# A change to a kernel

A Trainium2 kernel in raw Bass. Each change is traced through the code before it is run; then its result is given, and at the end why.

## The inputs

From the reference program:

~~~python
D_MODEL = 1024
BATCH = 1
SEQ = 512
DEPTH = 2
A_WIDTH = D_MODEL // 2
A_GROUPS = 4
A_GROUP_DIM = A_WIDTH // A_GROUPS
A_CHUNK = 128
HEAD_DIM = 64
B_HEADS = (D_MODEL // 2) // HEAD_DIM
B_KV_HEADS = 2
B_HPG = B_HEADS // B_KV_HEADS
B_WIDTH = B_HEADS * HEAD_DIM
KV_WIDTH = B_KV_HEADS * HEAD_DIM
N_BRANCH = 3
L_CMP = 32
STRIDE_CMP = 16
L_SEL = 64
N_SEL = 16
WINDOW = 256
QBLK = 128
SPLIT_SIZES = (A_WIDTH, A_WIDTH, B_WIDTH, KV_WIDTH, KV_WIDTH, KV_WIDTH, KV_WIDTH, KV_WIDTH, KV_WIDTH, B_HEADS * N_BRANCH)
IN_WIDTH = sum(SPLIT_SIZES)
POOL_WINDOWS = (2, 4, 8, 16)
POOL_GROUPS = 4
POOL_GROUP_DIM = D_MODEL // POOL_GROUPS
N_EXPERT_GROUPS = 4
EXPERTS_PER_GROUP = 8
D_EXPERT = 256
TOP_K_EXPERTS = 2
N_EVEN = (DEPTH + 1) // 2
N_ODD = DEPTH // 2
EPS = 1e-6
NEG_INF = -1e30
FORCE_SCORE = 1e4
kernel_name = 'hybrid_gmlp_nsa_pool_hmoe'
_drawn_inputs = setup_inputs
def setup_inputs(seed: int = 0) -> dict:
    key = jax.random.key(seed)
    keys = iter(jax.random.split(key, 32))
    def nrm(shape, scale):
        return jax.random.normal(next(keys), shape, jnp.float32) * scale
    def gain(shape, noise=0.05):
        return 1.0 + noise * jax.random.normal(next(keys), shape, jnp.float32)
    E, O, L = N_EVEN, N_ODD, DEPTH
    NG, EPG, F = N_EXPERT_GROUPS, EXPERTS_PER_GROUP, D_EXPERT
    return {
        'x': nrm((BATCH, SEQ, D_MODEL), 1.0),
        'mix_norm_even': gain((E, D_MODEL)),
        'w_in': nrm((E, D_MODEL, IN_WIDTH), D_MODEL ** -0.5),
        'a_v_gain': gain((E, A_GROUPS, A_GROUP_DIM)),
        'a_w_s': nrm((E, A_GROUPS, A_CHUNK, A_CHUNK), 0.5 * A_CHUNK ** -0.5),
        'a_b_s': gain((E, A_GROUPS, A_CHUNK), 0.1),
        'q_gain': gain((E, HEAD_DIM)),
        'k_gain': gain((E, N_BRANCH, HEAD_DIM)),
        'cmp_pe': nrm((E, L_CMP, HEAD_DIM), 0.5),
        'w_cmp_k': nrm((E, L_CMP, HEAD_DIM, HEAD_DIM), (L_CMP * HEAD_DIM) ** -0.5),
        'w_cmp_v': nrm((E, L_CMP, HEAD_DIM, HEAD_DIM), (L_CMP * HEAD_DIM) ** -0.5),
        'w_out': nrm((E, D_MODEL, D_MODEL), D_MODEL ** -0.5),
        'mix_norm_odd': gain((O, D_MODEL)),
        'w_pool': nrm((O, POOL_GROUPS, POOL_GROUP_DIM, POOL_GROUP_DIM), POOL_GROUP_DIM ** -0.5),
        'b_pool': nrm((O, POOL_GROUPS, POOL_GROUP_DIM), 0.01),
        'pool_scale': gain((O, D_MODEL), 0.1),
        'ffn_norm': gain((L, D_MODEL)),
        'w_router_group': nrm((L, D_MODEL, NG), D_MODEL ** -0.5),
        'b_router_group': nrm((L, NG), 0.01),
        'w_router_expert': nrm((L, D_MODEL, NG, EPG), D_MODEL ** -0.5),
        'b_router_expert': nrm((L, NG, EPG), 0.01),
        'w_exp_gate': nrm((L, NG, EPG, D_MODEL, F), D_MODEL ** -0.5),
        'w_exp_up': nrm((L, NG, EPG, D_MODEL, F), D_MODEL ** -0.5),
        'w_exp_down': nrm((L, NG, EPG, F, D_MODEL), F ** -0.5),
    }
def setup_inputs(seed=0):
    import zlib
    import numpy as np
    out = dict(_drawn_inputs(seed))
    spreads = {}
    factors = {'a_v_gain': 3.126,
     'k_gain': 3.462,
     'b_pool': 4.148,
     'b_router_group': 3.554,
     'b_router_expert': 2.988}
    for name, (base, spread) in spreads.items():
        noise = np.random.default_rng([zlib.crc32(name.encode()), seed]).standard_normal(out[name].shape)
        drawn = base * np.exp(spread * noise) if base else spread * noise
        out[name] = __import__('jax').numpy.asarray(drawn.astype(out[name].dtype))
    for name, factor in factors.items():
        out[name] = (out[name] * factor).astype(out[name].dtype)
    return out
~~~

## The kernel

This version passes the check below. Parts that the changes do not touch are left out, as marked.

~~~python
import concourse.bass as bass
from concourse import mybir
from contextlib import ExitStack
F32 = mybir.dt.float32
BF16 = mybir.dt.bfloat16
I32 = mybir.dt.int32
ALU = mybir.AluOpType
ACT = mybir.ActivationFunctionType
AX = mybir.AxisListType.X
P = 128
D = 1024
SEQ = 512
NB = SEQ // P
KD = D // P
NEG = -1e30
EPS = 1e-6
HD = 64
# ... lines 18 to 28 left out
def build(nc, t):
    ctx = ExitStack()
    with ctx:
        def sb(name, cols, dt=F32, parts=P):
            return ctx.enter_context(nc.sbuf_tensor(name, [parts, cols], dt))
        def sem(name):
            return ctx.enter_context(nc.semaphore(name))
        def sems(name, n):
            return [sem(f"{name}{i}") for i in range(n)]
        X = sb("x_rows", NB * D)
        NORM = sb("norm", 2 * NB * D)
        TMP = sb("tmp", 6144)
        W0 = sb("w_pair0", 12288)
        W1 = sb("w_pair1", 12288)
        R = sb("rest", 8192)
# ... lines 44 to 56 left out
        mix = sb("mix_small", 712)
        small = mix[:, 0:256]
        pair_mix = mix[:, 0:512]
        cmp_add = small[:, 0:128]
        cmp_01 = small[:, 128:256]
        nmax = mix[:, 256:320]
        psum_row = mix[:, 320:384]
        coef = mix[:, 384:448]
        gains = sb("gains", 4 * KD)
        r_bias = sb("r_bias", LAYERS * 36)
        w_r = sb("w_r", KD * 36)
# ... lines 68 to 70 left out
        kc_gain = mix[:, 256:320]
        pe = mix[:, 320:352]
# ... lines 73 to 75 left out
        hsq = mix[:, 352:400]
        hstd = mix[:, 400:448]
        hrstd = mix[:, 448:496]
        vsq = mix[:, 496:512]
        vstd = mix[:, 512:528]
        vrstd = mix[:, 528:544]
        minus_rstd = vrstd[:, 0:NB]
        gate = mix[:, 544:640]
        cmax = mix[:, 640:672]
        csum = mix[:, 672:704]
        csq = mix[:, 704:708]
        early_out = mix[:, 708:712]
        weight = TMP[:, 5888:5896]
        gather_at = TMP[:, 5896:5896 + PAIRS].bitcast(I32)
        scatter_at = TMP[:, 5928:5928 + PAIRS].bitcast(I32)
        far_weight = TMP[:, 5952:5960]
        last_weight = TMP[:, 5960:5968]
# ... lines 93 to 97 left out
        def bank(i):
            return ps[i // 2][:, i % 2, :]
        norm_dram = nc.dram_tensor("norm_rows", [SEQ, D], F32).ap()
        out_dram = nc.dram_tensor("expert_rows", [2 * SEQ, D], F32).ap()
        x3 = X[:, :].rearrange("p (b d) -> p b d", b=NB)
        xs = NORM[:, 0:4096].rearrange("p (b d) -> p b d", b=NB)
        xT = NORM[:, 4096:8192].rearrange("p (k t) -> p k t", k=KD)
        pooled = NORM[:, 4096:8192].rearrange("p (b k t) -> p b k t", b=NB, k=KD)
        YL = NORM[:, :].rearrange("p (k b d) -> p k b d", k=2, b=NB)
        wcmp = NORM[:, 0:4096].rearrange("p (w l e) -> p w l e", w=2, l=32)
        win = [W1[:, i * 4096:(i + 1) * 4096] for i in range(2)]
# ... lines 109 to 115 stand in the diff
        squares = TMP[:, 4096:6144]
        cmp_in = [TMP[:, 4096 + 1024 * i:5120 + 1024 * i].rearrange("p (l n) -> p l n", l=32) for i in range(2)]
        v_cmp = TMP[:, 4096:4608].rearrange("p (i g d) -> p i g d", i=4, g=2)
        zero_w = TMP[:, 4896:4928].bitcast(BF16)
        kcn = TMP[:, 4608:4736]
        kcsq = TMP[:, 4736:4800]
        kcT = TMP[:, 4864:4896]
        q = R[:, 0:2048].rearrange("p (b c) -> p b c", b=NB)
        qT = NORM[:, 0:2048].rearrange("p (i t) -> p i t", i=4)
        kT = R[:, 4096:5120].rearrange("p (r t) -> p r t", r=2)
        rawT = R[:, 5120:6144].rearrange("p (r t) -> p r t", r=2)
        v_gain = W1[:, 11776:12288]
        pT = R[:, 6144:8192].rearrange("p (u a h t) -> p u a h t", u=2, a=4, h=2)
        squares2 = R[:, 6144:7168]
        v_squares = R[:, 2048:4096].rearrange("p (b c) -> p b c", b=NB)
        sc = NORM[:, 2048:3072].rearrange("p (b h n) -> p b h n", b=NB, h=NH)
        scT = NORM[:, 3072:4096].rearrange("p (g t) -> p g t", g=2)
        pcT = R[:, 5120:6144].rearrange("p (j t) -> p j t", j=8)
        xg = [TMP[:, s * 1024:(s + 1) * 1024] for s in range(2)]
        xgT = TMP[:, 2048:3072].rearrange("p (k t) -> p k t", k=KD)
        sg = TMP[:, 3072:3328]
        hid = TMP[:, 3328:3584]
        hidT = TMP[:, 3584:3840].rearrange("p (j t) -> p j t", j=2)
        rx = [x.rearrange("p (k t) -> p k t", k=KD) for x in xg]
        dump = TMP[:, 3840:4864]
        ys = [TMP[:, 3840 + s * 1024:4864 + s * 1024] for s in range(2)]
        gu = [w.rearrange("p (a m n) -> p a m n", a=2, m=2) for w in (W0[:, 0:8192], W1[:, 0:8192], NORM[:, :])]
        dn = [w.rearrange("p (a n) -> p a n", a=2) for w in (W0[:, 8192:12288], W1[:, 8192:12288], R[:, 0:4096])]
        w_pool = R[:, 4096:6144].rearrange("p (c e) -> p c e", c=8)
        band = R[:, 6144:6656].rearrange("p (g t) -> p g t", g=4)
# ... lines 146 to 152 stand in the diff
        wu_rows = t["w_exp_up"].rearrange("l g e (p k) f -> (l g e) p (k f)", k=KD)
        wd_rows = t["w_exp_down"].rearrange("l g e (p j) d -> (l g e) p (j d)", j=2)
        CH = [("q", 1024, 512), ("kc_vc_ks_vs", 1536, 512), ("kw_vw_gates", 2048, 280),
              ("a_v", 512, 512), ("a_u", 0, 512)]
        UNITS = [(br, b, i) for b in range(NB) for br in range(2) for i in range(4)]
        def first_key(br, b):
            return 0 if br == 0 else max(0, b - 2)
        def key_blocks(un):
            br, b, _ = un
            return b + 1 - first_key(br, b)
        s_x = sems("x_loaded", NB)
        s_w = sems("win_loaded", len(CH))
        s_w0b = sem("first_win_second_half_loaded")
        s_gain = sem("first_gain_loaded")
        s_small = sem("small_loaded")
# ... lines 168 to 175 stand in the diff
        s_sq = sem("norm_squares")
        s_ms = sem("norm_mean")
        s_sd = sem("norm_std")
        s_rs = sem("norm_rstd")
        s_xs = sems("norm_rows", NB)
        s_tp = sem("norm_transposed")
        s_ta = sem("norm_evac_act")
        s_tv = sem("norm_evac_dve")
        s_pj = sem("proj_done")
# ... lines 185 to 224 left out
        s_op = sem("out_proj_done")
# ... lines 226 to 237 left out
        s_xg = sems("gathered", 2)
        s_xp = sem("slots_transposed")
        s_xe = sem("slotsT_ready")
        s_gul = [sems(f"gate_up_loaded_{k}_", 3) for k in ("low", "high")]
        s_dnl = sems("down_loaded", 3)
# ... lines 243 to 249 left out
        s_yo = sems("expert_rows_stored", 2)
# ... lines 251 to 260 left out
        s_pbs = sem("pool_bias_scaled")
        v_ix = sems("over_index", LAYERS)
        v_xg = sems("over_gathered", LAYERS)
        v_gul = sems("over_gate_up_loaded", LAYERS)
        v_dnl = sems("over_down_loaded", LAYERS)
        v_yo = sems("over_rows_stored", LAYERS)
        v_pe = sems("over_tensor_steps", LAYERS)
        v_act = sems("over_scalar_steps", LAYERS)
        v_dve = sems("over_vector_steps", LAYERS)
        s_wrg = sem("router_gained")
# ... lines 271 to 274 left out
        s_yl = sems("expert_out_loaded", NB)
# ... lines 276 to 279 left out
        s_ps = sem("pool_scaled")
# ... lines 281 to 285 left out
        s_dv = sem("dve_self")
        s_gp = sem("pool_self")
# ... lines 288 to 290 left out
        LOGIT_BANK = [6, 0]
        def raw_bank(l, b):
            return (4, 0, 4, 0)[b] if l == 0 else (6, 6, 6, 2)[b]
        def out_bank(b, half):
            return bank(7) if b < NB - 1 else bank(2 + half)
# ... lines 296 to 303 left out
        def half(l, i, h):
# ... lines 305 to 312 left out
        def take(name, n, dt=F32):
            cols = n if dt != BF16 else (n + 1) // 2
            view = TMP[:, 2048 + at[0]:2048 + at[0] + cols]
            rt[name] = view if dt == F32 else view.bitcast(dt)
            at[0] += cols
            return rt[name]
        take("lgt", 144); take("exin", 20); take("expo", 20); take("gmax", 4); take("eq4", 16); take("t4", 16)
        take("gmin", 4); take("ghot", 16); take("prod", 128); take("les", 32); take("m1", 4); take("eq8", 32)
        take("t8", 32); take("mi", 4); take("h1", 32); take("les2", 32); take("m2", 4); take("h2", 32)
        take("O", 256); take("Ob", 128, BF16); take("sE", 4); take("p1", 4); take("sl", 8); take("sli", 8, I32)
        take("pmi", 8, I32); take("pci", 8, I32); take("pm", 8); take("pc", 8); take("cnt", 1); take("ovc", 8)
        take("ovs", 1); take("ovB", 128, BF16); take("B", 32); take("ge", 128); take("A", 128); take("pS", 256)
# ... lines 325 to 336 stand in the diff
            gn = [t["mix_norm_even"][0], t["ffn_norm"][0], t["mix_norm_odd"][0], t["ffn_norm"][1]]
            def load_gain(n):
                if n == 2:
                    return sp.dma_start(gain_v[:, n, :].rearrange("p (g i) -> p g i", g=4),
                                        gn[n].rearrange("(g p i) -> p g i", g=4, i=2))
                return sp.dma_start(gain_v[:, n, :], gn[n].rearrange("(p k) -> p k", k=KD))
            def load_x(b):
                sp.dma_start(x3[:, b, :], t["x"][0, b * P:(b + 1) * P, :]).then_inc(s_x[b], 16)
            load_x(0)
            load_gain(0).then_inc(s_gain, 16)
# ... lines 347 to 351 left out
            def load_gate_up(l, i, h):
                s = SLOTS[l][i % 3]
                e = l * NE + 2 * i
                c = slice(1024 * h, 1024 * h + 1024)
                if i not in HALVED:
                    for m, rows in enumerate((wg_rows, wu_rows)):
                        sp.dma_start(gu[s][:, h, m, :], rows[e + h:e + h + 1].rearrange("a p f -> p (a f)"))\
                          .then_inc(s_gul[h][s], 16)
                    return
                for m, rows in enumerate((wg_rows, wu_rows)):
                    sp.dma_start(gu[s][:, :, m, c], rows[e:e + 2, :, c].rearrange("a p f -> p a f"))\
                      .then_inc(s_gul[h][s], 16)
            def load_down(l, i):
                s = SLOTS[l][i % 3]
                for a in range(2):
                    e = l * NE + 2 * i + a
                    sp.dma_start(dn[s][:, a, :], wd_rows[e:e + 1].rearrange("a p f -> p (a f)"))\
                      .then_inc(s_dnl[s], 16)
            def load_down_half(l, i, h):
                s = SLOTS[l][i % 3]
                for a in range(2):
                    e = l * NE + 2 * i + a
                    c = slice(512 * h, 512 * h + 512)
# ... lines 375 to 378 left out
            for h in range(2):
                ks = slice(4 * h, 4 * h + 4)
                sp.dma_start(win[0].rearrange("p (k n) -> p k n", k=KD)[:, ks, :],
                             w_first[:, ks, CH[0][1]:CH[0][1] + 512]).then_inc(s_w0b if h else s_w[0], 16)
# ... lines 383 to 388 left out
            sp.dma_start(rb[:, :, 0:4], t["b_router_group"].unsqueeze(0).to_broadcast([P, LAYERS, 4])).then_inc(s_small, 16)
            sp.dma_start(rb[:, :, 4:36], t["b_router_expert"].rearrange("l g e -> l (g e)").unsqueeze(0)
                          .to_broadcast([P, LAYERS, 32])).then_inc(s_small, 16)
            sp.dma_start(v_gain, t["a_v_gain"].rearrange("o g d -> o (g d)").to_broadcast([P, 512])).then_inc(s_small, 16)
            sp.dma_start(kc_gain[:, :], t["k_gain"][0, 0:1, :].to_broadcast([P, HD])).then_inc(s_small, 16)
            with nc.allow_non_contiguous_dma(reason="a few columns of small vectors"):
                for h in range(2):
                    r = slice(HD * h, HD * h + HD)
# ... lines 397 to 399 left out
                for h in range(2):
                    sp.dma_start(pe[HD * h:HD * h + HD, :], t["cmp_pe"][0].rearrange("l d -> d l")).then_inc(s_small, 16)
            load_router(sp, 0)
            sp.dma_start(ws_raw, t["a_w_s"][0].rearrange("g t s -> t g s")).then_inc(s_ws, 16)
            load_gate_up(0, 0, 0)
            load_gate_up(0, 0, 1)
            load_down(0, 0)
            sp.wait_ge(s_z0, 1)
            sp.dma_start(out_dram.rearrange("(r p) d -> p r d", p=P), zeros.unsqueeze(1).to_broadcast([P, 8, D]))\
              .then_inc(s_zst, 16)
            for ch in range(2, len(CH)):
                sp.wait_ge(s_pj, 4 * (ch - 1))
                load_win(ch)
                if ch == 2:
                    sp.wait_ge(s_tp, 2 * NB)
                    for w, name in enumerate(("w_cmp_k", "w_cmp_v")):
                        for g in range(2):
# ... lines 417 to 428 stand in the diff
                    sp.wait_ge(s_ob, NB)
                    sp.dma_start(w_pool.rearrange("p (g i) e -> p g i e", g=4),
                                 t["w_pool"][0].rearrange("g (p i) e -> p g i e", i=2)).then_inc(s_poolw, 16)
# ... lines 432 to 449 stand in the diff
                load_gate_up(l, 2, 1)
                for i in range(3, MAIN):
                    for h in range(2):
                        sp.wait_ge(s_gud, half(l, i - 3, h if i in HALVED else 1))
                        load_gate_up(l, i, h)
                    if 4 <= i <= 14 and i != OV + 1:
                        sp.wait_ge(s_y, pair(l, i - 4))
                        load_down(l, i - 1)
# ... lines 458 to 465 stand in the diff
                        w = SLOTS[l][OV % 3]
                        with sp.Fori(1, OVER_PAIRS + 1) as j:
                            with sp.If(n_over + 1 > j):
                                for a in range(2):
                                    row = l * NE + sp.value_load(over_tab[0:1, bass.ds(2 * j - 2 + a, 1)],
                                                                 min_val=0, max_val=NE - 1)
                                    if a == 0:
                                        sp.wait_ge(s_y, pair(l, OV))
                                        sp.wait_ge(v_pe[l], 4 * j - 2)
                                    for m, rows in enumerate((wg_rows, wu_rows)):
                                        sp.dma_start(gu[w][:, a, m, :], rows[bass.ds(row, 1)]
# ... lines 477 to 490 left out
                if l == 0:
                    for h in range(2):
                        load_gate_up(1, 0, h)
                    load_down(1, 0)
                    sp.wait_ge(s_gud, half(0, MAIN - 1, 1))
                    for h in range(2):
                        load_gate_up(1, 1, h)
                    sp.wait_ge(s_y, pair(0, MAIN - 1))
                    load_down(1, 1)
                    sp.wait_ge(s_cb, NB)
                    load_down(1, 2)
# ... lines 502 to 506 left out
        def _(pool):
# ... lines 508 to 555 left out
            def experts(l):
                def gather_rows(buf, index):
                    return pool.indirect_dma_start(
                        out=buf, out_offset=None, in_=norm_dram,
                        in_offset=bass.IndirectOffsetOnAxis(ap=index, axis=0),
                        bounds_check=SEQ - 1, oob_is_err=False)
                def scatter_rows(buf, index):
                    return pool.indirect_dma_start(
                        out=out_dram, out_offset=bass.IndirectOffsetOnAxis(ap=index, axis=0),
                        in_=buf, in_offset=None,
                        bounds_check=2 * SEQ - 1, oob_is_err=False)
                pool.wait_ge(s_tab, l + 1)
                pool.wait_ge(s_st, 16 * NB * (l + 1))
# ... lines 569 to 576 stand in the diff
                    if i:
                        pool.wait_ge(s_yr, 2 * pair(l, i - 1) - 2 * l)
                        scatter_rows(ys[(i - 1) % 2], scatter_at[:, i - 1:i]).then_inc(s_yo[(i - 1) % 2], 16)
                pool.wait_ge(s_yr, 2 * pair(l, OV) - 2 * l)
                scatter_rows(ys[OV % 2], scatter_at[:, OV:OV + 1]).then_inc(s_yo[OV % 2], 16)
                pool.wait_ge(s_pm, l + 1)
                n_over = pool.value_load(over_tab[0:1, MAX_OVER:MAX_OVER + 1], min_val=0, max_val=OVER_PAIRS)
                with pool.Fori(1, OVER_PAIRS + 1) as j:
                    with pool.If(n_over + 1 > j):
                        g.tensor_copy(gather_now[:, :], gather_at[:, bass.ds(j + (MAIN - 1), 1)]).then_inc(v_ix[l], 1)
# ... lines 587 to 595 left out
                pool.sem_inc(s_over, 1)
                gather_rows(xg[OV % 2], gather_at[:, OV + 2:OV + 3]).then_inc(s_xg[OV % 2], 16)
                for i in range(OV + 1, MAIN):
                    if i + 2 < MAIN:
                        pool.wait_ge(s_xp, pair(l, i))
                        gather_rows(xg[i % 2], gather_at[:, i + 2:i + 3]).then_inc(s_xg[i % 2], 16)
                    if i > OV + 1:
                        pool.wait_ge(s_yr, 2 * pair(l, i - 1) - 2 * l)
                        scatter_rows(ys[(i - 1) % 2], scatter_at[:, i - 1:i]).then_inc(s_yo[(i - 1) % 2], 16)
                for k in range(2):
# ... lines 606 to 615 stand in the diff
            for k in range(16):
                ins = g.memset(band0[:, 3, k:k + 1], 1.0 / (k + 1))
            link(ins)
            for i, w in enumerate((2, 4, 8, 16)):
                g.memset(band[:, i, :], 1.0 / w)
                ins = g.memset(spill[:, i, :], 1.0 / w)
                if w < 16:
                    g.memset(band0[:, i, w:P], 1.0 / w)
                    g.tensor_copy(band0[:, i, 0:w], band0[:, 3, 0:w])
            link(ins)
            for i, w in enumerate((2, 4, 8, 16)):
                for m in (band, band0):
                    select(m[:, i, :], 0.0, 0, [[1, P]], -1)
                    select(m[:, i, :], 0.0, w - 1, [[-1, P]], 1)
                    link(g.tensor_tensor(m[:, i, :], m[:, i, :], ident[:, :], ALU.subtract))
                select(spill[:, i, :], 0.0, w - 1 - P, [[-1, 16]], 1)
            pool.sem_inc(s_pool0, 1)
            pool.wait_ge(s_poolw, 48)
            scale = pool_sc.rearrange("p (g e) -> p g e", g=4)
            for i in range(2):
                wv = w_pool.rearrange("p (g i) e -> p g i e", g=4)[:, :, i, :]
# ... lines 637 to 642 stand in the diff
                pool.wait_ge(s_xs[b], 2)
                g.tensor_tensor(x3[:, b, :], x3[:, b, :], pool_b, ALU.add).then_inc(s_pb, 1)
            experts(1)
        @block.scalar
        def _(act):
            a = nc.scalar
            count = [0]
            def link(ins):
                count[0] += 1
# ... lines 652 to 659 left out
            def root(n, b):
                act.wait_ge(s_ms, stat(n, b))
                c = slice(n * NB + b, n * NB + b + 1)
                a.activation(std[:, c], std[:, c], ACT.Sqrt).then_inc(s_sd, 1)
            def rows(n, b):
# ... lines 665 to 671 left out
            def raw_out(l, b):
                act.wait_ge(s_rt, NB * l + b + 1)
                a.activation(rx[b % 2][:, 4:8, :], bank(raw_bank(l, b) + 1).rearrange("p (k t) -> p k t", k=4),
                             ACT.Copy).then_inc(s_rxa, 1)
            def pooled_out(b):
                act.wait_ge(s_pt2, b + 1)
                for k in range(4, 8):
                    ins = a.activation(pooled[:, b, k, :], bank(2 * (b % 2) + 1)[:, (k - 4) * P:(k - 3) * P], ACT.Copy,
                                       scale=gain_v[:, 2, k:k + 1])
# ... lines 681 to 685 left out
            def x_out(b):
                act.wait_ge(s_tp, 2 * b + 2)
                for k in range(4):
                    ins = a.activation(xT[:, 4 + k, b * P:(b + 1) * P], bank(2 * (b % 2) + 1)[:, k * P:(k + 1) * P], ACT.Copy,
                                       scale=gain_v[:, 0, 4 + k:5 + k])
# ... lines 691 to 731 left out
            link(a.activation(q_gain[:, :], q_gain[:, :], ACT.Copy, scale=HD ** -0.5))
# ... lines 733 to 748 left out
            a.activation(csq[0:HD, 1:2], csq[0:HD, 0:1], ACT.Sqrt).then_inc(s_std, 1)
# ... lines 750 to 768 left out
            def values_out(b):
                act.wait_ge(s_pv, b + 1)
                a.activation(xT[:, 4:8, b * P:(b + 1) * P], bank(6).rearrange("p (i t) -> p i t", i=4), ACT.Copy)\
# ... lines 772 to 782 left out
            def gated_out(k):
                act.wait_ge(s_yt, k + 1)
                a.activation(xT[:, k, :], bank(7), ACT.Copy).then_inc(s_yc, 1)
# ... lines 786 to 820 left out
            def experts(l):
                n = 1 + 2 * l
                def slots_out():
                    for k in range(4):
                        ins = a.activation(xgT[:, k, :], bank(0)[:, k * P:(k + 1) * P], ACT.Copy,
                                           scale=gain_v[:, n, k:k + 1])
# ... lines 827 to 840 left out
                for i in range(MAIN):
                    act.wait_ge(s_gud, half(l, i, 1))
# ... lines 843 to 882 left out
            rows(1, 0)
# ... lines 884 to 886 left out
            rows(1, 1)
            square(1, 2, dump)
            root(1, 2)
            rows(1, 2)
# ... lines 891 to 894 left out
            rows(1, 3)
# ... lines 896 to 898 left out
            for b in range(NB):
                square(2, b, dump)
                root(2, b)
                rows(2, b)
# ... lines 903 to 907 left out
            rows(3, 0)
# ... lines 909 to 912 left out
            rows(3, 1)
# ... lines 914 to 916 left out
            rows(3, 2)
# ... lines 918 to 921 left out
            rows(3, 3)
# ... lines 923 to 926 left out
        def _(dve):
# ... lines 928 to 935 left out
            def bc(ap, axis, shape):
                return ap.unsqueeze(axis).to_broadcast(shape)
            def mean(n, b):
                dve.wait_ge(s_sq, NB * n + b + 1)
                c = slice(n * NB + b, n * NB + b + 1)
                ve.tensor_scalar(std[:, c], ssq[:, c], 1.0 / D, EPS, ALU.mult, ALU.add).then_inc(s_ms, 1)
            def rroot(n, b):
                dve.wait_ge(s_sd, stat(n, b))
                c = slice(n * NB + b, n * NB + b + 1)
                ve.reciprocal(rstd[:, c], std[:, c]).then_inc(s_rs, 1)
            def raw_out(l, b):
                dve.wait_ge(s_rt, NB * l + b + 1)
                ve.tensor_copy(rx[b % 2][:, 0:4, :], bank(raw_bank(l, b)).rearrange("p (k t) -> p k t", k=4))\
                  .then_inc(s_rxv, 1)
            def mixer_add(b, half):
                dve.wait_ge(s_op, 2 * b + half + 1)
                dst = x3[:, b, half * 512:half * 512 + 512]
                tt(dst, dst, out_bank(b, half), ALU.add).then_inc(s_x1, 1)
# ... lines 954 to 965 left out
            def pooled_out(b):
                dve.wait_ge(s_pt2, b + 1)
                tt(pooled[:, b, 0:4, :], bank(2 * (b % 2)).rearrange("p (k t) -> p k t", k=4),
                   bc(gain_v[:, 2, 0:4], 2, [P, 4, P]), ALU.mult).then_inc(s_p2v, 1)
# ... lines 970 to 974 left out
            def x_out(b):
                dve.wait_ge(s_tp, 2 * b + 1)
                tt(xT[:, 0:4, b * P:(b + 1) * P], bank(2 * (b % 2)).rearrange("p (k t) -> p k t", k=4),
                   bc(gain_v[:, 0, 0:4], 2, [P, 4, P]), ALU.mult).then_inc(s_tv, 1)
# ... lines 979 to 990 left out
            ve.tensor_reduce(hsq[:, 0:32], squares.rearrange("p (a d) -> p a d", d=HD), AX, ALU.add)
            link(ve.tensor_reduce(hsq[:, 32:48], squares2.rearrange("p (a d) -> p a d", d=HD), AX, ALU.add))
            ve.tensor_scalar(hsq[:, :], hsq[:, :], 1.0 / HD, EPS, ALU.mult, ALU.add).then_inc(s_mean, 1)
# ... lines 994 to 997 left out
            qv = q.rearrange("p b (h d) -> p b h d", d=HD)
            hv = hrstd[:, 0:32].rearrange("p (b h) -> p b h", b=NB)
            for b in range(NB):
                tt(qv[:, b], qv[:, b], bc(hv[:, b], 2, [P, NH, HD]), ALU.mult).then_inc(s_qk_n, 1)
            for r in range(2):
                c0 = 256 + 256 * r
                for b in range(NB):
                    kk = kv[:, b, c0:c0 + 128].rearrange("p (g d) -> p g d", g=2)
                    ks = hrstd[:, 32 + 8 * r + 2 * b:34 + 8 * r + 2 * b]
                    ins = tt(kk, kk, bc(ks, 2, [P, 2, HD]), ALU.mult)
                ins.then_inc(s_qk_n, 1)
            dve.wait_ge(s_cz, 2)
            for r in range(2):
# ... lines 1011 to 1013 left out
                for half in range(2):
                    src = rawT[:, r, 16 * half:16 * half + 496].rearrange("p (n j) -> p j n", j=16)
                    ins = tt(cmp_in[r][:, 16 * half:16 * half + 16, 0:31], src,
                             bc(pe[:, 16 * half:16 * half + 16], 2, [P, 16, 31]), ALU.add)
# ... lines 1018 to 1028 left out
            link(ve.tensor_copy(kcn[0:HD, 0:HD], bank(2)[0:HD, 0:HD]))
            link(tt(kcsq[0:HD, :], kcn[0:HD, 0:HD], kcn[0:HD, 0:HD], ALU.mult))
            link(ve.tensor_reduce(csq[0:HD, 0:1], kcsq[0:HD, :], AX, ALU.add))
            ve.tensor_scalar(csq[0:HD, 0:1], csq[0:HD, 0:1], 1.0 / HD, EPS, ALU.mult, ALU.add).then_inc(s_mean, 1)
            dve.wait_ge(s_cz, 3)
            for gq in range(2):
                for h in range(4):
                    ins = ve.tensor_copy(v_cmp[32 * h:32 * h + 32, h, gq, :], bank(2)[64 + 32 * gq:96 + 32 * gq, 0:HD])
            ins.then_inc(s_vb, 1)
            dve.wait_ge(s_std, 2)
            link(ve.reciprocal(csq[0:HD, 2:3], csq[0:HD, 1:2]))
            link(ve.tensor_scalar(kcn[0:HD, 0:HD], kcn[0:HD, 0:HD], csq[0:HD, 2:3], None, ALU.mult))
            link(tt(kcn[0:HD, 0:HD], kcn[0:HD, 0:HD], kc_gain[0:HD, :], ALU.mult))
            ve.tensor_copy(kcn[0:HD, HD:2 * HD], kcn[0:HD, 0:HD]).then_inc(s_kn, 1)
# ... lines 1043 to 1083 left out
            def gated_out(k):
                dve.wait_ge(s_yt, k + 1)
                ve.tensor_copy(xT[:, k, :], bank(5)).then_inc(s_yv, 1)
# ... lines 1087 to 1159 left out
            def route(l):
# ... lines 1161 to 1164 left out
                link(tt(lgt, bank(LOGIT_BANK[l])[:, 0:144].rearrange("p (b c) -> p b c", b=NB),
# ... lines 1166 to 1204 left out
                link(tt(rt["ovc"][0:NE, :], rt["cnt"][0:NE, :].to_broadcast([NE, 8]), bounds[0:NE, :], ALU.is_gt))
                link(ve.tensor_reduce(rt["ovs"][0:NE, :], rt["ovc"][0:NE, :], AX, ALU.add))
                ve.tensor_copy(rt["ovB"][0:NE, :], rt["ovs"][0:NE, :].to_broadcast([NE, P])).then_inc(s_r5, 1)
# ... lines 1208 to 1211 left out
                ve.tensor_scalar(rt["ge"], rank, float(TILE), None, ALU.is_ge)
                link(tt(v3(rt["A"]), v3(rank), bc(slot0[:, :], 1, [P, NB, NE]), ALU.add))
                link(tt(v3(rt["ge"]), v3(rt["ge"]), bc(rt["B"], 1, [P, NB, NE]), ALU.mult))
                link(tt(rt["A"], rt["A"], rt["ge"], ALU.add))
                link(tt(rt["pS"].rearrange("p (c n) -> p c n", c=2), rt["O"].rearrange("p (c n) -> p c n", c=2),
                        bc(rt["A"], 1, [P, 2, 128]), ALU.mult))
                link(ve.tensor_reduce(rt["sl"], rt["pS"].rearrange("p (a e) -> p a e", e=NE), AX, ALU.add))
                link(ve.tensor_copy(rt["sli"], rt["sl"]))
                ve.tensor_single_scalar(rt["pmi"], rt["sli"], P - 1, ALU.bitwise_and)
# ... lines 1221 to 1226 stand in the diff
                link(tt(OCh, bc(col32[:, 0:PAIRS], 1, [P, 8, PAIRS]), bc(rt["pc"], 2, [P, 8, PAIRS]), ALU.is_equal))
                tt(OC[:, :, 0, :], OCh, bc(tok_lo[:, :], 2, [P, 8, PAIRS]), ALU.mult)
                tt(OC[:, :, 1, :], OCh, bc(tok_hi[:, :], 2, [P, 8, PAIRS]), ALU.mult)
                link(tt(OA, bc(col128[:, :], 1, [P, 8, P]), bc(rt["pm"], 2, [P, 8, P]), ALU.is_equal))
                dve.sem_inc(s_r7, 1)
                dve.wait_ge(s_r8, l + 1)
                link(ve.tensor_scalar(rt["tge"], bank(4)[:, PAIRS:2 * PAIRS], float(P), EMPTY, ALU.mult, ALU.add))
                link(tt(rt["tabf"], rt["tge"], bank(4)[:, 0:PAIRS], ALU.add))
                ve.tensor_copy(scatter_at[:, :], rt["tabf"])
# ... lines 1236 to 1245 left out
                link(tt(incl[0:1, :], rt["B"][0:1, NE - 1:NE].to_broadcast([1, 8]), incl[0:1, :], ALU.is_gt))
# ... lines 1247 to 1261 left out
            def experts(l):
                n = 1 + 2 * l
                def slots_out():
                    return tt(xgT[:, 4:8, :], bank(1).rearrange("p (k t) -> p k t", k=4),
                              bc(gain_v[:, n, 4:8], 2, [P, 4, P]), ALU.mult)
# ... lines 1267 to 1357 left out
        def _(pe_):
            te = nc.tensor
            mm = te.matmul
# ... lines 1361 to 1370 left out
            def keep_warm(n, o):
                for _ in range(n):
                    mm(o, identb, masks[:, 0:512], start=True, stop=True)
            def raw_rows(l, b):
                pe_.wait_ge(*x_ready(1 + 2 * l, b))
                if l and b == 0:
                    pe_.wait_ge(s_cb, NB)
                xv = x3[:, b, :].rearrange("p (c k) -> p k c", k=KD)
                for k in range(KD):
                    ins = te.transpose(bank(raw_bank(l, b) + k // 4)[:, (k % 4) * P:(k % 4 + 1) * P], xv[:, k, :],
# ... lines 1381 to 1392 stand in the diff
            def project(ch, b):
                n = CH[ch][2]
                w = win[ch % 2][:, 0:KD * n].rearrange("p (k n) -> p k n", k=KD)
                i = 4 * ch + b
                if b == 0:
                    pe_.wait_ge(s_w[ch], 16)
                if i >= 4:
                    pe_.wait_ge(s_pe_, i - 3)
                if ch == 0:
                    pe_.wait_ge(s_tv, b + 1)
                    pe_.wait_ge(s_ta, b + 1)
                for k in range(KD):
                    if i == 0 and k == 4:
                        pe_.wait_ge(s_w0b, 16)
                    ins = mm(bank(4 + i % 4)[:, 0:n], xT[:, k, b * P:(b + 1) * P], w[:, k, :],
# ... lines 1408 to 1437 left out
            for l in range(32):
                for w in range(2):
                    for g in range(2):
                        r = slice(64 * g, 64 * g + 64)
                        o = 64 * w + 32 * g
                        ins = mm(bank(2)[o:o + 32, 0:HD], cmp_in[w][r, l, :], wcmp[r, w, l, :],
# ... lines 1444 to 1456 left out
            def gate_rows(b, k0, k1):
# ... lines 1458 to 1461 left out
                for k in range(k0, k1):
                    ins = mm(bank(7), xT[:, k, b * P:(b + 1) * P], w[:, k, :], start=(k == 0), stop=(k == KD - 1))
                if k1 == KD:
                    ins.then_inc(s_pj, 1)
            def scores(n):
# ... lines 1467 to 1471 left out
                for h in range(2):
                    r = slice(HD * h, HD * h + HD)
                    ins = mm(bank(2 * (n % 2) + h)[:, 0:P * nb], qT[r, i, b * P:(b + 1) * P],
                             kT[r, br, f * P:(b + 1) * P], start=True, stop=True)
                ins.then_inc(s_qk, 1)
            def cmp_scores():
                pe_.wait_ge(s_kv, 1)
                pe_.wait_ge(s_pe_, 16)
                for i in range(4):
                    for g in range(2):
                        r = slice(HD * g, HD * g + HD)
                        ins = mm(bank(5 + g)[32 * i:32 * i + 32, :], kcT[r, :], qT[r, i, :], start=True, stop=True,
                                 tile_position=(HD * g, 32 * i))
# ... lines 1485 to 1492 left out
            def cmp_probs(half):
                if half == 0:
# ... lines 1495 to 1497 left out
                for j in range(4 * half, 4 * half + 4):
# ... lines 1499 to 1508 left out
            def spatial(gg):
# ... lines 1510 to 1515 left out
                mm(bank((5, 7)[gg % 2]), wsT[:, gg, :], v[:, :, gg * P:(gg + 1) * P], start=True, stop=True)\
                  .then_inc(s_zd, 1)
            def gated_rows(k):
                if k < 2:
                    pe_.wait_ge(s_ya, 3 + k)
                elif k == 2:
                    pe_.wait_ge(s_yv, 1)
                else:
                    pe_.wait_ge(s_yc, 1)
                for b in range(NB):
                    ins = te.transpose(bank((5, 7)[k % 2])[:, b * P:(b + 1) * P], u[:, b, k * P:(k + 1) * P], ident[:, :])
# ... lines 1527 to 1533 stand in the diff
                        pe_.wait_ge(s_x1, 2 * b + half)
# ... lines 1535 to 1543 stand in the diff
            def between(n):
                if n < 9:
                    gate_rows(1 + n // 3, (0, 3, 6)[n % 3], (3, 6, 8)[n % 3])
                if n == 5:
                    cmp_probs(0)
                if n == 6:
                    cmp_probs(1)
                if n == 8:
                    spatial_weights()
                if n == 9:
# ... lines 1554 to 1584 left out
            for n, un in enumerate(UNITS):
# ... lines 1586 to 1596 left out
                if n % 8 == 0:
                    pe_.wait_ge(s_ob, b) if b else pe_.wait_ge(s_c1, 2)
                    for h in range(2):
                        mm(bank(6)[HD * h:HD * h + HD, :], zero_w, masks[:, 0:512], start=True, stop=False)
                pe_.wait_ge(s_pa, n + 1)
                for a in range(nb):
                    for h in range(2):
                        vc = 384 + 256 * br + h * HD
                        mm(bank(6)[HD * h:HD * h + HD, i * P:(i + 1) * P], kv[:, f + a, vc:vc + HD],
                           pT[:, n % 2, a, h, :], start=False, stop=False)
                if n % 8 == 7:
                    pe_.wait_ge(s_c5, 2)
                    for i in range(4):
                        for h in range(2):
                            ins = mm(bank(6)[HD * h:HD * h + HD, i * P:(i + 1) * P], v_cmp[:, i, h, :],
# ... lines 1612 to 1623 left out
            def route(l):
# ... lines 1625 to 1627 left out
                for b in range(NB):
                    mm(bank(6)[0:NE, 0:1], Ob[:, b, :], ones[:, 0:1], start=(b == 0), stop=(b == NB - 1))
                for b in range(NB):
                    for b2 in range(b + 1):
                        ins = mm(bank(5)[:, b * NE:(b + 1) * NE], (earlier if b2 == b else ones)[:, :],
# ... lines 1633 to 1635 left out
                mm(bank(7)[:, 0:2 * NE], rt["ovB"][0:NE, :], prefix[:, :], start=True, stop=True).then_inc(s_r6, 1)
# ... lines 1637 to 1640 left out
                for a in range(8):
                    ins = mm(bank(4)[:, 0:2 * PAIRS], OA[:, a, :], OC[:, a, :], start=(a == 0), stop=(a == 7))
                ins.then_inc(s_r8, 1)
            def experts(l):
# ... lines 1645 to 1649 left out
                def gate_up(w, ks):
                    for k in ks:
                        for a in range(2):
                            ins = mm(bank(2)[64 * a:64 * a + 64, :], xgT[:, k, 64 * a:64 * a + 64],
# ... lines 1654 to 1660 left out
                def down(w, half):
                    for jj in range(2):
                        for a in range(2):
                            c0 = jj * D + half * 512
                            ins = mm(bank(4 + half)[64 * a:64 * a + 64, :], hidT[:, jj, 64 * a:64 * a + 64],
# ... lines 1666 to 1742 left out
                for b in range(NB):
                    for h in range(2):
                        pe_.wait_ge(s_ly, 2 * l + h + 1)
                        mm(bank(MIX_BANK[b] + h), pair_mix[:, b * P:(b + 1) * P], ys[1][:, 512 * h:512 * h + 512],
# ... lines 1747 to 1749 left out
            def pool_rows(b):
# ... lines 1751 to 1754 left out
                for c in range(KD):
# ... lines 1756 to 1758 left out
                    ins = mm(o, xv[:, b, :], (band0 if b == 0 else band)[:, g, :], start=True, stop=(b == 0))
                    if b:
                        ins = mm(o[:, 0:16], xv[:, b - 1, :], spill[:, g, :], start=False, stop=True)
                ins.then_inc(s_pt2, 1)
            def pool_proj(b):
# ... lines 1764 to 1767 left out
                for g in range(4):
                    for i in range(2):
                        ins = mm(ps[2][:, g // 2, (g % 2) * 256:(g % 2) * 256 + 256], pooled[:, b, 2 * g + i, :],
# ... lines 1771 to 1777 left out
            pe_.wait_ge(s_ps, 2)
# ... lines 1779 to 1795 left out
_INS = ['x', 'mix_norm_even', 'w_in', 'a_v_gain', 'a_w_s', 'a_b_s', 'q_gain', 'k_gain', 'cmp_pe', 'w_cmp_k',
        'w_cmp_v', 'w_out', 'mix_norm_odd', 'w_pool', 'b_pool', 'pool_scale', 'ffn_norm', 'w_router_group',
        'b_router_group', 'w_router_expert', 'b_router_expert', 'w_exp_gate', 'w_exp_up', 'w_exp_down']
# ... lines 1799 to 1814 left out
~~~

## The check

Each version is built for the chip and then run in the instruction-level simulator with its race detector on. The run must end, and the outputs must be finite and agree with the reference within bounds. A version can fail by a data race, a semaphore race, a deadlock, NaN or inf, wrong values, a read of memory that it has not written, or a refusal by the build. The simulator fills memory that was never written with NaN and refuses most reads of bytes that still belong to an earlier tile.

## Change 1, to the kernel above

~~~diff
--- before.py
+++ after.py
@@ -109,7 +109,7 @@
         kv = W1[:, 8192:11264].rearrange("p (b c) -> p b c", b=NB)
         ws_raw = W1[:, 11264:11776].rearrange("p (g s) -> p g s", g=4)
         wsT = W1[:, 11776:12288].rearrange("p (g t) -> p g t", g=4)
-        wout = W1[:, 0:8192].rearrange("p (k n) -> p k n", k=KD)
+        wout = [W1[:, 4096 * h:4096 * h + 4096].rearrange("p (k n) -> p k n", k=KD) for h in range(2)]
         u = TMP[:, 0:2048].rearrange("p (b c) -> p b c", b=NB)
         v = TMP[:, 2048:4096].rearrange("p (b c) -> p b c", b=NB)
         prob = R[:, 0:2048].rearrange("p (u h n) -> p u h n", u=2, h=2)
@@ -146,7 +146,7 @@
         band0 = R[:, 6656:7168].rearrange("p (g t) -> p g t", g=4)
         spill = spill_t[:, :].rearrange("p (g t) -> p g t", g=4)
         pool_b = R[:, 7168:8192]
-        pool_sc = R[:, 0:1024]
+        pool_sc = TMP[:, 4864:5888]
         gain_v = gains[:, :].rearrange("p (n k) -> p n k", n=4)
         zeros = TMP[:, 0:1024]
         wg_rows = t["w_exp_gate"].rearrange("l g e (p k) f -> (l g e) p (k f)", k=KD)
@@ -168,8 +168,7 @@
         s_wr = sem("router_loaded")
         s_wcmp = sem("wcmp_loaded")
         s_ws = sem("ws_loaded")
-        s_wout = sem("wout_first_half_loaded")
-        s_woutb = sem("wout_second_half_loaded")
+        s_wout = sems("wout_loaded", 2)
         s_poolw = sem("pool_weights_loaded")
         s_pool0 = sem("pool_consts")
         s_const = sem("consts")
@@ -325,12 +324,15 @@
         take("tabc", 512); take("tabr", 16); take("nst", 8); take("nsr", 1); take("tabf", PAIRS); take("tge", PAIRS)
         take("OCh", 8 * PAIRS); take("OC", 16 * PAIRS, BF16); take("OA", 1024, BF16); take("is_last", 8)
         assert at[0] <= 3840, at[0]
+        w_route = [[w.rearrange("p (k c) -> p k c", k=4) for w in pieces]
+                   for pieces in ((w_r[:, 0:144], w_r[:, 144:288]), (TMP[:, 5984:6128], mix[:, 512:656]))]
         def load_router(eng, l):
-            wr = w_r[:, :].rearrange("p (k c) -> p k c", k=KD)
-            eng.dma_start(wr[:, :, 0:4], t["w_router_group"][l].rearrange("(p k) g -> p k g", k=KD))\
-               .then_inc(s_wr, 16)
-            eng.dma_start(wr[:, :, 4:36], t["w_router_expert"][l].rearrange("(p k) g e -> p k (g e)", k=KD))\
-               .then_inc(s_wr, 16)
+            rg = t["w_router_group"][l].rearrange("(p k) g -> p k g", k=KD)
+            rexp = t["w_router_expert"][l].rearrange("(p k) g e -> p k (g e)", k=KD)
+            for h in range(2):
+                ks = slice(4 * h, 4 * h + 4)
+                eng.dma_start(w_route[l][h][:, :, 0:4], rg[:, ks, :]).then_inc(s_wr, 16)
+                eng.dma_start(w_route[l][h][:, :, 4:36], rexp[:, ks, :]).then_inc(s_wr, 16)
         block = ctx.enter_context(nc.Block())
         @block.sync
         def _(sp):
@@ -417,12 +419,17 @@
                             sp.dma_start(wcmp[64 * g:64 * g + 64, w], t[name][0].rearrange("l d e -> d l e"))\
                               .then_inc(s_wcmp, 16)
             sp.wait_ge(s_pj, 16)
-            for g in range(2):
-                rows = t["w_out"][0, 512 + 256 * g:768 + 256 * g, :]
-                sp.dma_start(wout[HD * g:HD * g + HD, 4:8, :], rows.rearrange("(i d) n -> d i n", d=HD))\
-                  .then_inc(s_woutb, 16)
+            def load_wout(h):
+                c = slice(512 * h, 512 * h + 512)
+                for g in range(2):
+                    rows = t["w_out"][0, 512 + 256 * g:768 + 256 * g, c]
+                    sp.dma_start(wout[h][HD * g:HD * g + HD, 4:8, :], rows.rearrange("(i d) n -> d i n", d=HD))\
+                      .then_inc(s_wout[h], 16)
+                sp.dma_start(wout[h][:, 0:4, :], t["w_out"][0, 0:512, c].rearrange("(k p) n -> p k n", p=P))\
+                  .then_inc(s_wout[h], 16)
+            load_wout(1)
             sp.wait_ge(s_pj, 20)
-            sp.dma_start(wout[:, 0:4, :], t["w_out"][0, 0:512, :].rearrange("(k p) n -> p k n", p=P)).then_inc(s_wout, 16)
+            load_wout(0)
             for l in range(LAYERS):
                 n = 1 + 2 * l
                 if l == 0:
@@ -432,18 +439,18 @@
                     sp.dma_start(pool_b, t["b_pool"].rearrange("o g e -> o (g e)").to_broadcast([P, D]))\
                       .then_inc(s_poolw, 16)
                     sp.dma_start(pool_sc, t["pool_scale"].to_broadcast([P, D])).then_inc(s_poolw, 16)
+                    load_down(0, 1)
+                    load_down(0, 2)
+                    load_router(sp, 1)
                 for b in range(NB):
-                    if l == 0 and b == NB - 1:
-                        sp.wait_ge(s_ps, 2)
-                        sp.wait_ge(s_pbs, 1)
-                        load_down(0, 2)
-                        sp.wait_ge(s_op, 2 * NB)
-                        load_gate_up(0, 1, 0)
                     sp.wait_ge(s_xs[b], n)
                     sp.dma_start(norm_dram[b * P:(b + 1) * P, :], xs[:, b, :]).then_inc(s_st, 16)
+                    if l == 0 and b == 0:
+                        sp.wait_ge(s_op, 2 * NB - 1)
+                        load_gate_up(0, 1, 0)
                 if l == 0:
+                    sp.wait_ge(s_op, 2 * NB)
                     load_gate_up(0, 1, 1)
-                    load_down(0, 1)
                 sp.wait_ge(s_st, 16 * NB * (l + 1))
                 sp.wait_ge(s_lg, NB * (l + 1))
                 load_gate_up(l, 2, 0)
@@ -458,8 +465,6 @@
                     if i in (OV, 14):
                         sp.wait_ge(s_y, pair(l, i - 3))
                         load_down(l, i)
-                    if l == 0 and i == 5:
-                        load_router(sp, 1)
                     if i == OV + 2:
                         sp.wait_ge(s_pm, l + 1)
                         n_over = sp.value_load(over_tab[0:1, MAX_OVER:MAX_OVER + 1], min_val=0, max_val=OVER_PAIRS)
@@ -569,8 +574,6 @@
                 for i in range(2):
                     gather_rows(xg[i], gather_at[:, i:i + 1]).then_inc(s_xg[i], 16)
                 for i in range(OV + 1):
-                    if l == 0 and i == 8:
-                        gain_router(1)
                     if i < OV:
                         pool.wait_ge(s_xp, pair(l, i))
                         gather_rows(xg[i % 2], gather_at[:, i + 2:i + 3]).then_inc(s_xg[i % 2], 16)
@@ -606,10 +609,11 @@
                     pool.wait_ge(s_yo[k], 16 * store_fill(l, 14 - k))
                 pool.sem_inc(s_all, 1)
             def gain_router(l):
-                pool.wait_ge(s_wr, 32 * (l + 1))
-                wr = w_r[:, :].rearrange("p (k c) -> p k c", k=KD)
-                g.tensor_tensor(wr, wr, gain_v[:, 1 + 2 * l, :].unsqueeze(2).to_broadcast([P, KD, 36]), ALU.mult)\
-                 .then_inc(s_wrg, 1)
+                pool.wait_ge(s_wr, 64 * (l + 1))
+                for h in range(2):
+                    wr = w_route[l][h]
+                    g.tensor_tensor(wr, wr, gain_v[:, 1 + 2 * l, 4 * h:4 * h + 4].unsqueeze(2).to_broadcast([P, 4, 36]),
+                                    ALU.mult).then_inc(s_wrg, 1)
             gain_router(0)
             pool.wait_ge(s_ob, NB)
             g.memset(band0[:, 3, 16:P], 1.0 / 16)
@@ -637,6 +641,7 @@
                 g.tensor_tensor(wv, wv, scale, ALU.mult).then_inc(s_ps, 1)
             link(g.tensor_tensor(pool_b, pool_b, pool_sc, ALU.mult))
             pool.sem_inc(s_pbs, 1)
+            gain_router(1)
             pool.wait_ge(s_zst, 16)
             experts(0)
             for b in range(NB):
@@ -1221,6 +1226,7 @@
                 link(ve.tensor_single_scalar(rt["pci"], rt["sli"], 7, ALU.logical_shift_right))
                 ve.tensor_copy(rt["pm"], rt["pmi"])
                 link(ve.tensor_copy(rt["pc"], rt["pci"]))
+                dve.wait_ge(s_pbs, 1)
                 OA = rt["OA"].rearrange("p (a n) -> p a n", a=8)
                 OCh = rt["OCh"].rearrange("p (a n) -> p a n", a=8)
                 OC = rt["OC"].rearrange("p (a m n) -> p a m n", a=8, m=2)
@@ -1381,12 +1387,11 @@
                                        ident[:, :])
                 ins.then_inc(s_rt, 1)
             def logits(l, b):
-                wr = w_r[:, :].rearrange("p (k c) -> p k c", k=KD)
-                pe_.wait_ge(s_wrg, l + 1)
+                pe_.wait_ge(s_wrg, 2 * (l + 1))
                 pe_.wait_ge(s_rxa, NB * l + b + 1)
                 pe_.wait_ge(s_rxv, NB * l + b + 1)
                 for k in range(KD):
-                    ins = mm(bank(LOGIT_BANK[l])[:, b * 36:(b + 1) * 36], rx[b % 2][:, k, :], wr[:, k, :],
+                    ins = mm(bank(LOGIT_BANK[l])[:, b * 36:(b + 1) * 36], rx[b % 2][:, k, :], w_route[l][k // 4][:, k % 4, :],
                              start=(k == 0), stop=(k == KD - 1))
                 ins.then_inc(s_lg, 1)
             pe_.wait_ge(s_const, 1)
@@ -1527,7 +1532,7 @@
                 ins.then_inc(s_yt, 1)
             def out_proj(b, half, j0, j1):
                 if j0 == 0:
-                    pe_.wait_ge(s_woutb, 32)
+                    pe_.wait_ge(s_wout[half], 48)
                     pe_.wait_ge(s_ob, b + 1)
                     pe_.wait_ge(s_yc, 2)
                     if b < NB - 1 and 2 * b + half:
@@ -1535,9 +1540,8 @@
                 for j in range(j0, j1):
                     k = (j + 4) % KD
                     if k == 0:
-                        pe_.wait_ge(s_wout, 16)
                         pe_.wait_ge(s_yv, 2)
-                    ins = mm(out_bank(b, half), xT[:, k, b * P:(b + 1) * P], wout[:, k, half * 512:(half + 1) * 512],
+                    ins = mm(out_bank(b, half), xT[:, k, b * P:(b + 1) * P], wout[half][:, k, :],
                              start=(j == 0), stop=(j == KD - 1))
                 if j1 == KD:
                     ins.then_inc(s_op, 1)
~~~

### Trace

1. The diff, in order.
 - `wout` becomes two column halves, `W1[0:4096]` and `W1[4096:8192]`.
 - `pool_sc` moves from `R[0:1024]` to `TMP[4864:5888]`.
 - `s_wout`/`s_woutb` become `sems("wout_loaded", 2)`.
 - `w_route` is new: layer 0 in `w_r`, layer 1 in `TMP[5984:6128]` and `mix[512:656]`. `load_router` issues four DMAs on `s_wr`.
 - `load_wout(1)` follows `s_pj` 16 and `load_wout(0)` follows `s_pj` 20.
 - `load_down(0,1)`, `load_down(0,2)` and `load_router(sp, 1)` come after `s_ob`. `load_gate_up(0,1,0)` waits `s_op` 7 and `(0,1,1)` waits 8. The old router load at `i == 5` goes.
 - `gain_router(1)` moves before `experts(0)`. It waits `64 * (l + 1)` and increments `s_wrg` twice.
 - DVE gains `wait_ge(s_pbs, 1)` in `route`; `logits` and `out_proj` follow the new views and counts.

2. `wout` memory. Chunk 3 uses `win[1]`, which is `W1[4096:8192]`; `s_pj` 16 means chunks 0 to 3 are done, so `load_wout(1)` overwrites nothing live. Chunk 4 uses the other half, and `s_pj` 20 frees it. Each half receives two [64,4,512] DMAs and one [128,4,512] DMA: 3 × 16 = 48, the value in `pe_.wait_ge(s_wout[half], 48)`. Sources and destinations agree in shape, and the rows written (0–63 and 64–127 for k 4–7, all rows for k 0–3) cover every read.

3. Can `out_proj(0,0)` now wait for a load that PE itself holds back? `load_wout(0)` needs `s_pj` 20, and the last `gate_rows` comes at n = 8. `out_proj` also waits `s_yc` 2, which follows `spatial_weights` at n = 8. The wait therefore stands after the work that it needs; no cycle.

4. `load_gate_up(0,1,0)` after `s_op` 7. `mixer_add` fixes the order of `s_op` as 2b + half + 1, so 7 leaves only (3,1), which reads `wout[1]`, `W1[4096:8192]`. In the form for `i not in HALVED`, h = 0 writes `gu[s][:, 0]`, columns 0 to 4095, all of `wout[0]` and none of `wout[1]`. In the halved form it would touch both experts' columns. `HALVED` and `SLOTS` are in lines left out, so the halved case is not assumed. (0,1,1) waits for all eight.

5. `load_down(0,1)` goes to `W1[8192:12288]` if slot 1 is W1, which the old `s_op` wait suggests. It now waits only `s_ob` 4. Tenants: `kv`, `ws_raw`, `wsT`, `v_gain`. `kv` is last read by the PV matmuls that precede `s_ob` 4. `wsT` is read by `spatial`. `out_proj` for b < 3 uses bank 7 and b = 3 uses banks 2 and 3, which points to `out_proj` 0 to 2 running inside the unit loop, after all four `spatial` calls. The placing lines, 1554 to 1584, are left out; what is printed shows no conflict.
 `load_down(0,2)` goes to `R[0:4096]`: `prob` feeds the transposes before PV, `q` and `v_squares` are older, and `pool_sc` has left that range. Its old waits on `s_ps` and `s_pbs` can go with it.

6. `pool_sc` in `TMP[4864:5888]`. Older tenants are `kcT`, `zero_w`, `squares` and `cmp_in`; `zero_w` is last read at n = 24, before `s_ob` 4. `dump` ends at 4864. `ys[1]` starts there and is used in the experts.
 Does `route` scratch reach it before Pool has read it? The takes sum to 1566 at the end of `pS` and 2103 at `nsr`. `scatter_at` to `far_weight` leaves PAIRS at most 24, so `tge` ends at 2151 at most, `OCh` at 2343, `OC` at 2535, `OA` at 3047, `is_last` at 3055. `pool_sc` begins at offset 2816. Only `OA` and `is_last` can reach it. `dve.wait_ge(s_pbs, 1)` stands before `OA` is written, and Pool signals after its last `pool_sc` read through `link`. The writer of `is_last` is not printed. `s_pbs` depends on `s_ob`, `s_poolw` and Pool's earlier work and waits, none of which needs DVE's route, so that wait closes.

7. Layer 1's router columns. `TMP[5984:6128]` lies above `last_weight` (5968) and below 6144. `mix[512:656]` held `vstd`, `vrstd`, `gate` and 16 columns of `cmax`, all attention or projection values whose consumers lead to `s_ob`. `pair_mix` ends at 512. Lines 68 to 75 and 93 to 97 are left out in part. No overlap that is live shows.

8. `s_wrg`: Pool increments it 1, 2 for layer 0, then 3, 4. `logits(0)` waits 2 and `logits(1)` waits 4. One engine makes these increments from successive instructions and each wait covers the layer's pair. The gain operand [P,4,36] matches `wr`.

9. `s_wr`. Layer 0's four DMAs bring 64 and layer 1's another 64. Pool runs `gain_router(0)`: `pool.wait_ge(s_wr, 64)`. Can layer 1's DMAs be in flight while that wait is still open?
 The old call sat at `i == 5` in the expert loop, after `s_gud` waits. Those need expert matmuls, which need `logits(0)`, which needs `s_wrg`, which Pool gives only after its layer 0 wait. The chain closed the semaphore.

10. The new call follows `sp.wait_ge(s_ob, NB)`. SP's printed waits between `load_router(sp, 0)` and it are on `s_z0`, `s_pj`, `s_tp` and `s_ob`; none is on `s_wr` or `s_wrg`, and SP's way from `s_pj` 16 onward is fully printed. Does `s_ob` 4 depend on Pool having passed `gain_router(0)`? Pool's next instruction after it is `pool.wait_ge(s_ob, NB)`, so Pool gives attention nothing in between except `s_wrg`. The printed reader of `s_wrg` is `logits`, which for layer 0 writes bank 6, where the PV sums sit until `s_ob` 4. The logits therefore come after `s_ob`, not before. Nothing printed orders Pool's wait before layer 1's DMAs are issued.

11. Would SP's queue order supply it? The Trainium skill's page "DMA: Bandwidth & Descriptors" says that completion is not FIFO per issuing engine and that engines finish separately. It says that two DMAs in flight on one semaphore can satisfy the earlier one's count with the later one's increments. For example, layer 0 at 63 plus one early +1 from layer 1 gives 64 with one share of layer 0 not landed. On HWDGE the sequencer posts 16 − k at once for a DMA on k engines. In practice layer 0's load is long done by `s_ob`, so values would probably be right, but the wait for 64 can be met by different increments. That is a semaphore race, and the `w_r` read in `gain_router(0)` loses its proof of order with it.

12. `gain_router(1)`: the wait for 128 is the full total and its loads do not depend on Pool having passed it, so no deadlock. Its gain row 3 rests on an early load whose wait is left out.

13. Weighing. `wout`, `pool_sc`, the counts and the early weight loads close, apart from unseen `HALVED` and `is_last` lines. The one open order in printed code is `s_wr`, shared by both layers without the intervening dependency that the removed call site had. The forecast is that the race detector reports a semaphore race on `s_wr`. The remaining doubt is whether an unseen link orders the two loads.

Verdict before the run: it fails with a semaphore race (chance of passing: 30 in 100).

### Result

The version passed the check. It also gave the right result on a Trainium2 chip.

## Why change 1 passed

A near version failed with a data race:

~~~text
RaceCondition: Single-core race (core 0)
WRITE(tmp) without proper synchronization with prior op READ(tmp) which is Pool instruction #99, but this WRITE is only synchronized with Pool instructions through #37.
Prior Instruction I-753 :  PL TensorTensor out=[dt.float32@rest_set+7168:[[8192, 128], [1, 1024]]] in=[dt.float32@rest_set+7168:[[8192, 128], [1, 1024]], dt.float32@tmp_set+4864:[[6144, 128], [1, 1024]]] op=AluOpType.mult  update:S[pool_self]++1
[cut]
~~~

From that version to this one:

~~~diff
--- before.py
+++ after.py
@@ -1227,4 +1227,5 @@
                 ve.tensor_copy(rt["pm"], rt["pmi"])
                 link(ve.tensor_copy(rt["pc"], rt["pci"]))
+                dve.wait_ge(s_pbs, 1)
                 OA = rt["OA"].rearrange("p (a n) -> p a n", a=8)
                 OCh = rt["OCh"].rearrange("p (a n) -> p a n", a=8)
~~~

The place most easily broken is the move `pool_sc = TMP[:, 4864:5888]`. Router scratch starts at `TMP[2048]`. The takes reach 1566 at `pS` and 2103 at `nsr`. `tabf`, `tge`, `OCh` and `OC` add 18 × `PAIRS`, at most 432, so `OA` can span `TMP[4583:5095]` and cross 4864.

Pool last reads `pool_sc` in `link(g.tensor_tensor(pool_b, pool_b, pool_sc, ALU.mult))`, and only then does `pool.sem_inc(s_pbs, 1)`. DVE now has `dve.wait_ge(s_pbs, 1)` before `OA` is written. Pool reaches that increment without needing DVE's route, so the wait adds no cycle.

The near version lacks only that wait. Its message names the Pool multiply, `rest_set+7168` by `tmp_set+4864`, as the prior read; the unordered write was synchronized only through Pool instruction 37, while the read is 99. The printed part of the message does not name the writer; `OA` is likely. In the kernel before the change `pool_sc` stood in `R[0:1024]`, which `OA` does not touch.

The deciding rule, from the code and the message: bytes another engine still reads must not be rewritten without a wait on that reader's completion.

The trace in hindsight. Steps 11 and 13 went wrong. They took the missing dependency between `pool.wait_ge(s_wr, 64 * (l + 1))` and `load_router(sp, 1)`, which step 10 rightly found, as enough for a report. The printed code has no such dependency, and the skill page's warning about two DMAs in flight on one semaphore is real. But as a fault on the chip it needs layer 0's load still in flight when layer 1's is issued. The code shows `load_router(sp, 0)` before the `w_in` chunks 2 to 4, and `load_router(sp, 1)` after `s_ob` 4, at the end of attention. Step 11 itself noted the load would be long done, then called it a semaphore race anyway, and step 13 forecast the report. The check raised none; why the detector stayed silent is not shown. Layer 1's increments are safe if they are ordered after Pool's wait, or after the layer 0 increments that it counted.

Step 6 was right: it found the `OA` overlap and the line that closes it. Step 13 should have named it as the riskiest access.

To carry over. When a buffer moves into a region shared with another engine's scratch, add up the scratch offsets and find the wait that puts the old reader before the first overlapping write. For a semaphore shared by two DMA loads, ask also whether both can be in flight together.
